# A change to a kernel

A Trainium2 kernel in Tile for eight cores. Each change is traced through the code before it is run; then its result is given, and at the end why.

## The inputs

From the reference program:

~~~python
D_MODEL = 1024
BATCH = 1
SEQ = 1024
DEPTH = 1
N_MIXERS = 3
N_RET = (DEPTH + 2) // N_MIXERS
N_GDN = (DEPTH + 1) // N_MIXERS
N_SSD = DEPTH // N_MIXERS
D_FF = 4 * D_MODEL
NORM_EPS = 1e-6
CONV_K = 4
RET_HEADS = 4
RET_DK = D_MODEL // RET_HEADS
RET_DV = 2 * D_MODEL // RET_HEADS
RET_QK = RET_HEADS * RET_DK
RET_V = RET_HEADS * RET_DV
RET_IN = 2 * RET_QK + 2 * RET_V
RET_CHUNK = 128
RET_ROPE_BASE = 10000.0
GDN_QK_HEADS = 8
GDN_V_HEADS = 16
GDN_DK = 128
GDN_DV = 128
GDN_QK = GDN_QK_HEADS * GDN_DK
GDN_V = GDN_V_HEADS * GDN_DV
GDN_CONV_CH = 2 * GDN_QK + GDN_V
GDN_IN = GDN_CONV_CH + GDN_V + 2 * GDN_V_HEADS
GDN_CHUNK = 64
SSD_D_INNER = 2 * D_MODEL
SSD_HEAD_DIM = 64
SSD_HEADS = SSD_D_INNER // SSD_HEAD_DIM
SSD_GROUPS = 8
SSD_STATE = 128
SSD_CONV_CH = SSD_D_INNER + 2 * SSD_GROUPS * SSD_STATE
SSD_IN = SSD_D_INNER + SSD_CONV_CH + SSD_HEADS
SSD_CHUNK = 128
kernel_name = 'hybrid_ret_gdn_ssd_adaln_trunk'
_drawn_inputs = setup_float32
def setup_float32(seed: int = 0) -> dict:
    key = jax.random.key(0)
    ks = jax.random.split(key, 26)
    def nrm(i, shape, scale):
        return jax.random.normal(ks[i], shape, jnp.float32) * scale
    return {
        'x': nrm(0, (BATCH, SEQ, D_MODEL), 1.0),
        'c': nrm(1, (BATCH, D_MODEL), 1.0),
        'ada_w': nrm(2, (DEPTH, D_MODEL, 6 * D_MODEL), 0.1 * D_MODEL ** -0.5),
        'ada_b': nrm(3, (DEPTH, 6 * D_MODEL), 0.01),
        'norm_mix_g': 1.0 + nrm(4, (DEPTH, D_MODEL), 0.02),
        'norm_mlp_g': 1.0 + nrm(5, (DEPTH, D_MODEL), 0.02),
        'mlp_w1': nrm(6, (DEPTH, D_MODEL, D_FF), D_MODEL ** -0.5),
        'mlp_w2': nrm(7, (DEPTH, D_FF, D_MODEL), D_FF ** -0.5),
        'final_norm_g': 1.0 + nrm(8, (D_MODEL,), 0.02),
        'ret_w_in': nrm(9, (N_RET, D_MODEL, RET_IN), D_MODEL ** -0.5),
        'ret_w_out': nrm(10, (N_RET, RET_V, D_MODEL), RET_V ** -0.5),
        'gdn_w_in': nrm(11, (N_GDN, D_MODEL, GDN_IN), D_MODEL ** -0.5),
        'gdn_conv_w': nrm(12, (N_GDN, CONV_K, GDN_CONV_CH), CONV_K ** -0.5),
        'gdn_A_log': jnp.log(jax.random.uniform(ks[13], (N_GDN, GDN_V_HEADS), jnp.float32, 1.0, 16.0)),
        'gdn_dt_bias': _dt_bias(ks[14], (N_GDN, GDN_V_HEADS)),
        'gdn_norm_g': 1.0 + nrm(15, (N_GDN, GDN_DV), 0.02),
        'gdn_w_out': nrm(16, (N_GDN, GDN_V, D_MODEL), GDN_V ** -0.5),
        'ssd_w_in': nrm(17, (N_SSD, D_MODEL, SSD_IN), D_MODEL ** -0.5),
        'ssd_conv_w': nrm(18, (N_SSD, CONV_K, SSD_CONV_CH), CONV_K ** -0.5),
        'ssd_conv_b': nrm(19, (N_SSD, SSD_CONV_CH), 0.01),
        'ssd_A_log': jnp.log(jax.random.uniform(ks[20], (N_SSD, SSD_HEADS), jnp.float32, 1.0, 16.0)),
        'ssd_dt_bias': _dt_bias(ks[21], (N_SSD, SSD_HEADS)),
        'ssd_D': 1.0 + nrm(22, (N_SSD, SSD_HEADS), 0.1),
        'ssd_norm_g': 1.0 + nrm(23, (N_SSD, SSD_D_INNER), 0.02),
        'ssd_w_out': nrm(24, (N_SSD, SSD_D_INNER, D_MODEL), SSD_D_INNER ** -0.5),
    }
def setup_float32(seed=0):
    import zlib
    import numpy as np
    out = dict(_drawn_inputs(seed))
    spreads = {}
    factors = {'norm_mlp_g': 3.246, 'final_norm_g': 2.986}
    for name, (base, spread) in spreads.items():
        noise = np.random.default_rng([zlib.crc32(name.encode()), seed]).standard_normal(out[name].shape)
        drawn = base * np.exp(spread * noise) if base else spread * noise
        out[name] = __import__('jax').numpy.asarray(drawn.astype(out[name].dtype))
    for name, factor in factors.items():
        out[name] = (out[name] * factor).astype(out[name].dtype)
    return out
def setup_inputs():
    return {k: jnp.asarray(v).astype(jnp.bfloat16) for k, v in setup_float32(0).items()}
~~~

## The kernel

This version passes the check below.

~~~python
from contextlib import ExitStack
import ml_dtypes
import numpy as np
import concourse.bass as bass
import concourse.tile as tile
from concourse import mybir
from concourse.libnrt import get_dma_mask_from_physical, logical_to_physical_core_id
F32 = mybir.dt.float32
BF16 = mybir.dt.bfloat16
ACT = mybir.ActivationFunctionType
ALU = mybir.AluOpType
ENG = mybir.EngineType
GROUPS = [list(range(8))]
D = 1024
S = 1024
NH = 4
DK = 256
DV = 512
FF = 4096
EPS = 1e-6
P = 128
def input_shard_spec():
    return {}
def _tables():
    pos = np.arange(S, dtype=np.float32)
    inv = np.float32(10000.0) ** (-np.linspace(0.0, 1.0, DK // 2, dtype=np.float32))
    ang = pos[None, :] * inv[:, None]
    cs = np.stack([np.cos(ang), np.sin(ang)], 1).astype(np.float32)
    lg = np.log1p(-np.exp2(-5.0 - np.arange(NH))).astype(np.float64)
    s = np.arange(S, dtype=np.float64)
    dec = np.exp((512.0 - s)[None, :] * lg[:, None]) * (DK ** -0.5)
    dec = dec.reshape(NH, 8, P).transpose(0, 2, 1)
    epst = EPS * np.exp(2.0 * (512.0 - s)[None, :] * lg[:, None])
    epst = epst.reshape(NH, 8, P).transpose(1, 2, 0)
    mask = (np.arange(2 * P)[None, :] >= np.arange(P)[:, None]).astype(np.float32)
    return cs, np.ascontiguousarray(dec, np.float32), np.ascontiguousarray(epst, np.float32), mask
def kernel(tc, ins, outs):
    nc = tc.nc
    bf = ml_dtypes.bfloat16
    cs_np, dec, epst, mask = _tables()
    t_cs = nc.inline_tensor(cs_np.astype(bf), "t_cs")
    t_dec = nc.inline_tensor(dec, "t_dec")
    t_eps = nc.inline_tensor(epst, "t_eps")
    t_mask = nc.inline_tensor(mask, "t_mask")
    t_id = nc.inline_tensor(np.eye(P, dtype=np.float32).astype(bf), "t_id")
    out = outs[0].rearrange("o s d -> (o s) d") if len(outs[0].shape) == 3 else outs[0]
    x = ins["x"][0]
    ada_w = ins["ada_w"][0].rearrange("(k p) n -> p k n", p=P)
    w_in = ins["ret_w_in"][0].rearrange("(k p) n -> p k n", p=P)
    w_out = ins["ret_w_out"][0].rearrange("(k p) n -> p k n", p=P)
    w1 = ins["mlp_w1"][0].rearrange("(k p) n -> p k n", p=P)
    w2 = ins["mlp_w2"][0].rearrange("(k p) n -> p k n", p=P)
    with ExitStack() as es:
        es.enter_context(tc.manual_schedule(engines={ENG.PE, ENG.Activation, ENG.DVE, ENG.Pool, ENG.SP}))
        per = es.enter_context(tc.sbuf_pool(name="per", bufs=1))
        wp = es.enter_context(tc.sbuf_pool(name="wp", bufs=1))
        ps = es.enter_context(tc.psum_pool(name="ps", bufs=8))
        def bank(dt=F32):
            return ps.tile([P, 512 if dt == F32 else 1024], dt, name="bk", tag="bk")
        stgc = per.tile([8, P], BF16, name="stgc")
        stgn = per.tile([8, P], BF16, name="stgn")
        stg = per.tile([56, P], BF16, name="stg")
        ident = per.tile([P, P], BF16, name="ident")
        w1_sb = [per.tile([P, 8, 512], BF16, name=f"w1_{g}") for g in range(4)]
        w2_sb = [per.tile([P, 4, D], BF16, name=f"w2_{g}") for g in range(4)]
        xmy = per.tile([P, D], BF16, name="xmy")
        fng = per.tile([P, D], BF16, name="fng")
        dcol = per.tile([P, 8], F32, name="dcol")
        epsc = per.tile([P, NH], F32, name="epsc")
        msk = per.tile([P, 2 * P], F32, name="msk")
        recv0 = per.tile([P, 8, P], BF16, name="recv0")
        recv1 = per.tile([P, 8, 65], F32, name="recv1")
        recv1b = recv1[:].rearrange("p s f -> p (s f)").bitcast(BF16).rearrange("p (s f) -> p s f", s=8)
        vecT = per.tile([P, 64], F32, name="vecT")
        cond = per.tile([P, 8], BF16, name="cond")
        mod1 = per.tile([P, 2], F32, name="mod1")
        mod1a = per.tile([P, 8, 2], F32, name="mod1a")
        mod2 = per.tile([P, 4], F32, name="mod2")
        mod2a = per.tile([P, 8, 4], F32, name="mod2a")
        g1c = per.tile([P, 8], F32, name="g1c")
        s1c = per.tile([P, 8], F32, name="s1c")
        g2c = per.tile([P, 8], F32, name="g2c")
        s2c = per.tile([P, 8], F32, name="s2c")
        gtb = per.tile([P, 16], F32, name="gtb")
        gt1 = per.tile([P, D], BF16, name="gt1")
        gt2 = per.tile([P, D], BF16, name="gt2")
        ssx = per.tile([P, 8], F32, name="ssx")
        rx = per.tile([P, 8], F32, name="rx")
        mhalf = per.tile([P, NH], F32, name="mhalf")
        ones = per.tile([P, 1], BF16, name="ones")
        wo_sb = [wp.tile([P, 4, D], BF16, name=f"wo_{i}", offset=i * 8192) for i in range(4)]
        early = ExitStack()
        ea = early.enter_context(tc.sbuf_pool(name="ea", bufs=1))
        tmp = early.enter_context(tc.sbuf_pool(name="tmp", bufs=1))
        r1 = early.enter_context(tc.sbuf_pool(name="r1", bufs=1))
        r2 = early.enter_context(tc.sbuf_pool(name="r2", bufs=1))
        hT = ea.tile([P, 8, S], BF16, name="hT")
        wx = ea.tile([P, 8, DK], BF16, name="wx")
        wv = ea.tile([P, 8, 256], BF16, name="wv")
        wg = ea.tile([P, 8, 256], BF16, name="wg")
        cs = ea.tile([P, 2, S], BF16, name="cs")
        xr_ = [ea.tile([P, 2, 512], BF16, name=f"xr{h}") for h in range(2)]
        qk = [ea.tile([P, 2, 2, 512], BF16, name=f"qk{h}") for h in range(2)]
        vN = ea.tile([P, 8, 256], BF16, name="vN")
        gT = ea.tile([P, 2, S], BF16, name="gT")
        xs = r1.tile([P, 8, D], BF16, name="xs", offset=0)
        pT = r1.tile([P, 4, 384], BF16, name="pT", offset=0)
        kN = r1.tile([P, 6, DK], BF16, name="kN", offset=3072)
        st = r1.tile([P, 3, 2, 256], BF16, name="st", offset=6144)
        ada1 = r2.tile([P, 8, 256], BF16, name="ada1", offset=0)
        ada2 = r2.tile([P, 8, 512], BF16, name="ada2", offset=4096)
        o2 = r2.tile([P, 2, S], BF16, name="o2", offset=0)
        send0 = r2.tile([P, 8, P], BF16, name="send0", offset=4096)
        send1 = r2.tile([P, 8, 65], F32, name="send1", offset=6144)
        send1b = send1[:].rearrange("p s f -> p (s f)").bitcast(BF16).rearrange("p (s f) -> p s f", s=8)
        loads = []
        def after(ld, other):
            tc.add_manual_dep(
                ld.ins, other.ins.name,
                mybir.DependencyInfo(mybir.DependencyClass.Sync, mybir.DependencyReason.DATA), reason="pace",
            )
        def load(o, i, depth=2, gate=None):
            ld = nc.sync.dma_start(out=o, in_=i)
            if depth and len(loads) >= depth:
                after(ld, loads[-depth])
            if gate is not None:
                after(ld, gate)
            loads.append(ld)
            return ld
        row = lambda ap: ap[tuple(slice(None) for _ in ap.shape)].flatten().rearrange("(r f) -> r f", f=P)
        xrw = x.rearrange("(b p) d -> p b d", p=P)
        nc.gpsimd.dma_start(out=stgc[:, :], in_=row(ins["c"]))
        nc.gpsimd.dma_start(out=stg[0:48, :], in_=row(ins["ada_b"]))
        nc.gpsimd.dma_start(out=stg[48:56, :], in_=row(ins["norm_mix_g"]))
        nc.gpsimd.dma_start(out=stgn[:, :], in_=row(ins["norm_mlp_g"]))
        nc.scalar.dma_start(out=ident[:], in_=t_id[:, :])
        load(xs[:, 0, :], xrw[:, 0, :])
        loads.append(nc.scalar.dma_start(out=xs[:, 1, :], in_=xrw[:, 1, :]))
        pid = nc.sync.partition_id()
        pair = pid // 2
        half = pid % 2
        load(ada1[:], ada_w[:, :, bass.ds(pid * 256, 256)], depth=0)
        load(xs[:, 2, :], xrw[:, 2, :], depth=0)
        load(xs[:, 3, :], xrw[:, 3, :], depth=0)
        load(wv[:, 0:4, :], w_in[:, 0:4, bass.ds(pid * 256 + 2048, 256)], depth=4)
        def load_wo(i, gate=None):
            load(wo_sb[i][:], w_out[:, i * 4 : i * 4 + 4, :], gate=gate)
        def load_w1(f, gate=None):
            load(w1_sb[f][:], w1[:, :, bass.ds(half * 2048 + f * 512, 512)], gate=gate)
        def load_w2(f, gate=None):
            load(w2_sb[f][:], w2[:, bass.ds(half * 16 + f * 4, 4), :], gate=gate)
        nc.vector.memset(ones[:], 1.0)
        nc.vector.memset(mhalf[:], -0.5)
        lut = per.tile([P, 1], F32, name="lut")
        nc.scalar.activation(lut[:], mhalf[:, 0:1], ACT.Silu)
        warm = per.tile([P, P], BF16, name="warm")
        nc.vector.memset(warm[:], 1.0)
        def keep_warm(n):
            pw = bank()
            for _ in range(n):
                nc.tensor.matmul(pw[:, 0:P], lhsT=warm[:], rhs=warm[:], start=True, stop=True)
        def rsq(dst, src, eps, n):
            nc.gpsimd.tensor_scalar(out=dst, in0=src, scalar1=eps, scalar2=None, op0=ALU.add)
            nc.gpsimd.tensor_tensor(out=dst, in0=dst, in1=mhalf[:, 0:n], op=ALU.pow)
        def matvec(dst, w, ncols):
            pm = bank()
            for j in range(ncols):
                for k in range(8):
                    nc.tensor.matmul(
                        pm[:, j : j + 1], lhsT=w[:, k, j * P : (j + 1) * P], rhs=cond[:, k : k + 1],
                        start=(k == 0), stop=(k == 7),
                    )
            return nc.scalar.copy(dst[:], pm[:, 0:ncols])
        coll = ExitStack()
        cc = coll.enter_context(
            tc.collective(
                replica_groups=GROUPS, sems=6,
                shared_outs=[mod1a[:], mod2a[:], qk[0][:], qk[1][:], recv0[:], recv1[:]],
            )
        )
        def allgather(i, dst, src):
            inc = cc.remote_dma_broadcast_einops(dst[:], src[:], remote_sem=cc.sems[i], repeat="R p f -> S p R f")
            cc.wait_inc(cc.sems[i], inc, acquire=[dst[:]])
        tb = {}
        def xsq(i, engs):
            for b in (2 * i, 2 * i + 1):
                jk = tmp.tile([P, D], BF16, name="jk", tag=f"jk{b % 2}")
                if engs[b % 2] == "a":
                    nc.scalar.activation(jk[:], xs[:, b, :], ACT.Square, accum_out=ssx[:, b : b + 1])
                else:
                    nc.vector.scalar_tensor_tensor(
                        out=jk[:], in0=xs[:, b, :], scalar=1.0, in1=xs[:, b, :], op0=ALU.mult, op1=ALU.mult,
                        accum_out=ssx[:, b : b + 1],
                    )
                if i == 0:
                    rsq(rx[:, b : b + 1], ssx[:, b : b + 1], D * EPS, 1)
            if i:
                rsq(rx[:, 2 * i : 2 * i + 2], ssx[:, 2 * i : 2 * i + 2], D * EPS, 2)
        def xscale(i):
            for b in (2 * i, 2 * i + 1):
                nc.vector.tensor_scalar(
                    out=xs[:, b, :], in0=xs[:, b, :], scalar1=rx[:, b : b + 1], scalar2=D ** 0.5,
                    op0=ALU.mult, op1=ALU.mult,
                )
        def xtrans(i):
            tb[i] = [bank(BF16) for _ in range(2)]
            for b in (2 * i, 2 * i + 1):
                for k in range(8):
                    c0 = (k % 4) * 256 + (b % 2) * P
                    nc.tensor.transpose(tb[i][k // 4][:, c0 : c0 + P], xs[:, b, k * P : (k + 1) * P], ident[:])
        def xevac(i):
            for k in range(8):
                src = tb[i][k // 4][:, (k % 4) * 256 : (k % 4 + 1) * 256]
                dst = hT[:, k, i * 256 : (i + 1) * 256]
                if k < 4:
                    nc.vector.tensor_scalar(
                        out=dst, in0=src, scalar1=g1c[:, k : k + 1], scalar2=s1c[:, k : k + 1],
                        op0=ALU.mult, op1=ALU.add,
                    )
                else:
                    nc.scalar.activation(dst, src, ACT.Identity, bias=s1c[:, k : k + 1], scale=g1c[:, k : k + 1])
        def x_banks():
            return [bank(), bank()]
        def x_mm(pq, lo, n):
            for par in range(2):
                c0 = lo % 512
                for k in range(8):
                    nc.tensor.matmul(
                        pq[par][:, c0 : c0 + n], lhsT=wx[:, k, par::2], rhs=hT[:, k, lo : lo + n],
                        start=(k == 0), stop=(k == 7),
                    )
        def x_evac(pq):
            eo = []
            for par in range(2):
                e = tmp.tile([P, 512], BF16, name=f"eo{par}", tag=f"eo{par}")
                nc.scalar.copy(e[:], pq[par][:])
                eo.append(e)
            return eo
        def rope(hf, eo):
            ts = slice(hf * 512, (hf + 1) * 512)
            e, o = eo
            t1 = tmp.tile([P, 512], BF16, name="t1", tag="t1")
            t2 = tmp.tile([P, 512], BF16, name="t2", tag="t2")
            t3 = tmp.tile([P, 512], BF16, name="t3", tag="t3")
            t4 = tmp.tile([P, 512], BF16, name="t4", tag="t4")
            nc.vector.tensor_mul(out=t1[:], in0=e[:], in1=cs[:, 0, ts])
            nc.vector.tensor_mul(out=t2[:], in0=o[:], in1=cs[:, 1, ts])
            nc.vector.tensor_sub(out=xr_[hf][:, 0, :], in0=t1[:], in1=t2[:])
            nc.vector.tensor_mul(out=t3[:], in0=e[:], in1=cs[:, 1, ts])
            nc.vector.tensor_mul(out=t4[:], in0=o[:], in1=cs[:, 0, ts])
            return nc.vector.tensor_add(out=xr_[hf][:, 1, :], in0=t3[:], in1=t4[:])
        def exchange(hf):
            sem = cc.sems[2 + hf]
            inc = 0
            for arm in tc.SwitchCoreId([ENG.Pool], n=128):
                pnc, rid = arm.pa.pnc, arm.pa.rid
                inc = 0
                for to in (pnc ^ 1, pnc):
                    mask = get_dma_mask_from_physical(int(arm), int(arm) - pnc + to)
                    inc += bin(mask).count("1")
                    cc.remote_dma(
                        qk[hf][:, pnc % 2, :, :], xr_[hf][:], remote_sem=sem, pid=to, routing_id=rid,
                        dma_engine_mask=mask,
                    )
            cc.wait_inc(sem, inc, acquire=[qk[hf][:]])
        def proj_v(b):
            pv2 = bank()
            for i in range(2):
                for k in range(8):
                    nc.tensor.matmul(
                        pv2[:, i * 256 : (i + 1) * 256], lhsT=hT[:, k, (b + i) * P : (b + i + 1) * P], rhs=wv[:, k, :],
                        start=(k == 0), stop=(k == 7),
                    )
            nc.scalar.copy(vN[:, b : b + 2, :].rearrange("p b f -> p (b f)"), pv2[:])
        def proj_g(m, hf):
            ts = slice(hf * 512, (hf + 1) * 512)
            pg = bank()
            for k in range(8):
                nc.tensor.matmul(
                    pg[:], lhsT=wg[:, k, m * P : (m + 1) * P], rhs=hT[:, k, ts], start=(k == 0), stop=(k == 7)
                )
            nc.scalar.activation(gT[:, m, ts], pg[:], ACT.Silu)
        xsq(0, "av")
        pv = bank(BF16)
        keep_warm(24)
        nc.tensor.transpose(pv[:, 0:8], stgc[:, :], ident[0:8, 0:8])
        nc.scalar.activation(cond[:], pv[:, 0:8], ACT.Silu)
        keep_warm(16)
        got1 = matvec(mod1, ada1, 2)
        pv = bank(BF16)
        nc.tensor.transpose(pv[:, 0:56], stg[:, :], ident[0:56, 0:56])
        allgather(0, mod1a, mod1)
        load(wv[:, 4:8, :], w_in[:, 4:8, bass.ds(pid * 256 + 2048, 256)], depth=0, gate=got1)
        load(wx[:], w_in[:, :, bass.ds((pid % 2) * 1024 + pair * 256, 256)], depth=0)
        load(xs[:, 4:6, :], xrw[:, 4:6, :], depth=3)
        load(xs[:, 6:8, :], xrw[:, 6:8, :], depth=3)
        load(wg[:], w_in[:, :, bass.ds(pid * 256 + 4096, 256)])
        load(cs[:], t_cs[:, :, :])
        load(ada2[:], ada_w[:, :, bass.ds(pid * 512 + 2048, 512)])
        load(dcol[:], t_dec[bass.ds(pair, 1), :, :].rearrange("o p j -> (o p) j"), depth=3)
        load(epsc[:], t_eps[bass.ds(pid, 1), :, :].rearrange("o p j -> (o p) j"), depth=4)
        load(msk[:], t_mask[:, :], depth=5)
        load(xmy[:], x[bass.ds(pid * P, P), :], depth=6)
        load(fng[:], ins["final_norm_g"][:].partition_broadcast(P), depth=6)
        for i in range(4):
            load_wo(i)
        load_w1(0)
        load(w1_sb[1][:, 0:4, :], w1[:, 0:4, bass.ds(half * 2048 + 512, 512)])
        xscale(0)
        nc.vector.tensor_copy(out=vecT[:, 0:56], in_=pv[:, 0:56])
        xtrans(0)
        xsq(1, "aa")
        keep_warm(14)
        m1 = mod1a[:].rearrange("p r j -> p (r j)")
        nc.vector.tensor_add(out=g1c[:], in0=m1[:, 8:16], in1=vecT[:, 8:16])
        nc.vector.tensor_add(out=s1c[:], in0=m1[:, 0:8], in1=vecT[:, 0:8])
        nc.vector.scalar_tensor_tensor(
            out=g1c[:], in0=g1c[:], scalar=1.0, in1=vecT[:, 48:56], op0=ALU.add, op1=ALU.mult
        )
        xevac(0)
        pv0 = [bank(), bank()]
        for k in range(8):
            for b in range(2):
                nc.tensor.matmul(
                    pv0[b][:, 0:256], lhsT=hT[:, k, b * P : (b + 1) * P], rhs=wv[:, k, :],
                    start=(k == 0), stop=(k == 7),
                )
        for b in range(2):
            nc.scalar.copy(vN[:, b, :], pv0[b][:, 0:256])
        xscale(1)
        xtrans(1)
        xevac(1)
        xsq(2, "av")
        pq = x_banks()
        x_mm(pq, 0, 256)
        proj_v(2)
        x_mm(pq, 256, 256)
        eo = x_evac(pq)
        xscale(2)
        xtrans(2)
        xsq(3, "av")
        xevac(2)
        proj_g(0, 0)
        pv = bank(BF16)
        nc.tensor.transpose(pv[:, 0:8], stgn[:, :], ident[0:8, 0:8])
        nc.vector.tensor_copy(out=vecT[:, 56:64], in_=pv[:, 0:8])
        matvec(mod2, ada2, 4)
        allgather(1, mod2a, mod2)
        xscale(3)
        xtrans(3)
        xevac(3)
        rope(0, eo)
        exchange(0)
        proj_g(1, 0)
        pq = x_banks()
        x_mm(pq, 512, 512)
        eo = x_evac(pq)
        m2 = mod2a[:].rearrange("p r j -> p (r j)")
        nc.vector.tensor_add(out=gtb[:, 0:8], in0=m2[:, 0:8], in1=vecT[:, 16:24])
        nc.vector.tensor_add(out=s2c[:], in0=m2[:, 8:16], in1=vecT[:, 24:32])
        nc.vector.tensor_add(out=g2c[:], in0=m2[:, 16:24], in1=vecT[:, 32:40])
        nc.vector.tensor_add(out=gtb[:, 8:16], in0=m2[:, 24:32], in1=vecT[:, 40:48])
        nc.vector.scalar_tensor_tensor(
            out=g2c[:], in0=g2c[:], scalar=1.0, in1=vecT[:, 56:64], op0=ALU.add, op1=ALU.mult
        )
        nc.vector.tensor_scalar(out=g2c[:], in0=g2c[:], scalar1=D ** 0.5, scalar2=None, op0=ALU.mult)
        def gate_bc(gi):
            gbc = tmp.tile([P, 8, P], BF16, name="gbc", tag=f"gbc{gi}")
            nc.vector.tensor_copy(out=gbc[:], in_=gtb[:, gi * 8 : gi * 8 + 8].unsqueeze(2).to_broadcast([P, 8, P]))
            return gbc
        def gate_row(gbc, gt):
            for n in range(2):
                pgt = bank()
                for k in range(4):
                    nc.tensor.matmul(
                        pgt[:, k * P : (k + 1) * P], lhsT=gbc[:, n * 4 + k, :], rhs=ident[:], start=True, stop=True
                    )
                nc.scalar.activation(gt[:, n * 512 : (n + 1) * 512], pgt[:], ACT.Copy, bias=1.0)
        def k_trans(js):
            pk = bank(BF16)
            for i, j in enumerate(js):
                for c in range(2):
                    nc.tensor.transpose(
                        pk[:, i * DK + c * P : i * DK + (c + 1) * P], qk[j // 4][:, 1, c, (j % 4) * P : (j % 4 + 1) * P],
                        ident[:],
                    )
            for i, j in enumerate(js):
                nc.scalar.activation(kN[:, j, :], pk[:, i * DK : (i + 1) * DK], ACT.Copy, scale=dcol[:, j : j + 1])
        def scores(ch):
            pp = bank()
            hf = ch // 2
            for i in range(2):
                kj = (ch % 2) * 2 + i
                for c in range(2):
                    nc.tensor.matmul(
                        pp[:, i * 256 : i * 256 + 256 - i * P], lhsT=qk[hf][:, 1, c, kj * P : (kj + 1) * P],
                        rhs=qk[hf][:, 0, c, kj * P : (ch % 2 + 1) * 256], start=(c == 0), stop=(c == 1),
                    )
            for i in range(2):
                cs_ = slice(i * 256, i * 256 + 256 - i * P)
                nc.vector.scalar_tensor_tensor(
                    out=pT[:, ch, cs_], in0=pp[:, cs_], scalar=dcol[:, 2 * ch + i : 2 * ch + i + 1],
                    in1=msk[:, 0 : 256 - i * P], op0=ALU.mult, op1=ALU.mult,
                )
        def state_add(ch):
            pst = bank()
            for c in range(2):
                for j in (2 * ch, 2 * ch + 1):
                    nc.tensor.matmul(
                        pst[:, c * 256 : (c + 1) * 256], lhsT=kN[:, j, c * P : (c + 1) * P], rhs=vN[:, j, :],
                        start=(j == 2 * ch), stop=(j == 2 * ch + 1),
                    )
            new = st[:, ch, :, :].rearrange("p c f -> p (c f)")
            if ch == 0:
                nc.scalar.copy(new, pst[:])
            else:
                nc.vector.tensor_add(out=new, in0=pst[:], in1=st[:, ch - 1, :, :].rearrange("p c f -> p (c f)"))
        def pv_mm(m, hf, split=False):
            ms = slice(m * P, (m + 1) * P)
            po = bank()
            def evac(src, lo, n):
                mul = nc.vector.tensor_mul(
                    out=snd[m][:, lo // P : (lo + n) // P, 0:P],
                    in0=src.rearrange("p (b t) -> p b t", t=P),
                    in1=gT[:, m, lo : lo + n].rearrange("p (b t) -> p b t", t=P),
                )
                nc.scalar.activation(o2[:, m, lo : lo + n], src, ACT.Square)
                return mul
            for ch in (2 * hf, 2 * hf + 1):
                c0 = (ch % 2) * 256
                if split and ch % 2:
                    evac(po[:, 0:256], hf * 512, 256)
                    po = bank()
                nc.tensor.matmul(
                    po[:, c0 : c0 + 256], lhsT=vN[:, 2 * ch, ms], rhs=pT[:, ch, 0:256], start=True, stop=False
                )
                nc.tensor.matmul(
                    po[:, c0 + P : c0 + 256], lhsT=vN[:, 2 * ch + 1, ms], rhs=pT[:, ch, 256:384],
                    start=False, stop=(ch == 0),
                )
                for c in range(2 if ch else 0):
                    nc.tensor.matmul(
                        po[:, c0 : c0 + 256], lhsT=st[:, ch - 1, c, ms], rhs=qk[hf][:, 0, c, c0 : c0 + 256],
                        start=False, stop=(c == 1),
                    )
            if split:
                return evac(po[:, 256:512], hf * 512 + 256, 256)
            return evac(po[:], hf * 512, 512)
        gbc0 = gate_bc(0)
        rope(1, eo)
        exchange(1)
        gbc1 = gate_bc(1)
        proj_v(4)
        gate_row(gbc0, gt1)
        proj_v(6)
        gate_row(gbc1, gt2)
        nc.vector.tensor_scalar(out=fng[:], in0=fng[:], scalar1=D ** 0.5, scalar2=None, op0=ALU.mult)
        def wo_gate(ks, eng):
            for k in ks:
                w = wo_sb[k // 4][:, k % 4, :]
                eng.tensor_mul(out=w, in0=w, in1=gt1[:])
        k_trans((0, 1, 2, 3))
        scores(0)
        scores(1)
        wo_gate((0, 2, 4), nc.vector)
        wo_gate((14, 9, 11), nc.gpsimd)
        proj_g(0, 1)
        state_add(0)
        k_trans((4, 5))
        scores(2)
        scores(3)
        state_add(1)
        snd = (send0[:], send1b)
        rcv = (recv0[:], recv1b)
        def a2a(i, dst, src):
            inc = cc.remote_dma_broadcast_einops(
                dst[:], src[:], remote_sem=cc.sems[i], rearrange="R p S f -> S p R f"
            )
            cc.wait_inc(cc.sems[i], inc, acquire=[dst[:]])
        state_add(2)
        pv_mm(0, 0)
        m0 = pv_mm(0, 1, True)
        wo_gate((6, 8, 10), nc.vector)
        a2a(4, recv0, send0)
        load(w1_sb[1][:, 4:8, :], w1[:, 4:8, bass.ds(half * 2048 + 512, 512)], depth=0, gate=m0)
        load(w1_sb[2][:, 0:4, :], w1[:, 0:4, bass.ds(half * 2048 + 1024, 512)], depth=0)
        wo_gate((13, 15), nc.gpsimd)
        proj_g(1, 1)
        pv_mm(1, 0)
        pv_mm(1, 1, True)
        wo_gate((12,), nc.vector)
        py = [[None] * 2 for h in range(NH)]
        def oproj(h, n, m):
            if m == 0:
                py[h][n] = bank()
            for R in (2 * h, 2 * h + 1):
                k = R * 2 + m
                nc.tensor.matmul(
                    py[h][n][:], lhsT=rcv[m][:, R, 0:P], rhs=wo_sb[k // 4][:, k % 4, n * 512 : (n + 1) * 512],
                    start=(m == 0 and R == 2 * h), stop=(m == 1 and R == 2 * h + 1),
                )
        oproj(0, 0, 0)
        oproj(0, 1, 0)
        pss = bank()
        for b in range(8):
            for m in range(2):
                nc.tensor.matmul(
                    pss[:, b : b + 1], lhsT=o2[:, m, b * P : (b + 1) * P], rhs=ones[:], start=(m == 0), stop=(m == 1)
                )
        sent = nc.vector.tensor_copy(out=send1[:, :, 64], in_=pss[:, 0:8])
        a2a(5, recv1, send1)
        wo_gate((1, 3, 5), nc.vector)
        coll.close()
        aslot = nc.scalar.partition_id() % 2
        aother = 1 - aslot
        early.close()
        load(w1_sb[2][:, 4:8, :], w1[:, 4:8, bass.ds(half * 2048 + 1024, 512)], depth=0, gate=sent)
        load(w1_sb[3][:], w1[:, :, bass.ds(half * 2048 + 1536, 512)], depth=0)
        for f in range(8):
            load(
                w2_sb[f // 2][:, f % 2 * 2 : f % 2 * 2 + 2, :], w2[:, bass.ds(half * 16 + f * 2, 2), :],
                depth=2 if f < 2 or f > 4 else 3,
            )
        late = es.enter_context(tc.sbuf_pool(name="late", bufs=1, reuse_waits="tile"))
        ltmp = es.enter_context(tc.sbuf_pool(name="ltmp", bufs=2, reuse_waits="tile"))
        x1 = late.tile([P, D], F32, name="x1")
        hn = late.tile([P, D], BF16, name="hn")
        h2T = late.tile([P, 8, 129], BF16, name="h2T")
        h2r = late.tile([P, 8, P], BF16, name="h2r")
        rrow = late.tile([P, P], BF16, name="rrow")
        bcol = late.tile([P, 16], F32, name="bcol")
        onesq = late.tile([P, P], BF16, name="onesq")
        dgr = late.tile([P, P], BF16, name="dgr")
        rr = late.tile([P, NH], F32, name="rr")
        sx = late.tile([P, 16], F32, name="sx")
        aT = [late.tile([P, 2, 4, P], BF16, name=f"aT{g}") for g in range(4)]
        z = [late.tile([P, D], BF16, name=f"z{i}") for i in range(2)]
        zr = [late.tile([P, D], BF16, name=f"zr{i}") for i in range(2)]
        u = [late.tile([P, D], F32, name=f"u{i}") for i in range(2)]
        ob = late.tile([P, D], BF16, name="ob")
        fb = late.tile([P, 896], BF16, name="fb")
        fl = late.tile([P, 65], F32, name="fl")
        oa = late.tile([P, 4, D], BF16, name="oa")
        ol = late.tile([P, 4, D], BF16, name="ol")
        rl = late.tile([P, 4, 65], F32, name="rl")
        rlb = rl[:].rearrange("p s f -> p (s f)").bitcast(BF16).rearrange("p (s f) -> p s f", s=4)
        nc.gpsimd.memset(onesq[:], 1.0)
        nc.gpsimd.tensor_copy(out=h2T[:, :, P], in_=s2c[:])
        fin = ExitStack()
        cc = fin.enter_context(
            tc.collective(
                replica_groups=GROUPS, sems=12,
                shared_outs=[h2r[:], zr[0][:], zr[1][:], oa[:], ol[:], rl[:]],
            )
        )
        def pair_send(sends):
            for arm in tc.SwitchCoreId([ENG.Pool], n=128):
                pnc = arm.pa.pnc
                for sem, own, dst, src in sends:
                    to = pnc if own else pnc ^ 1
                    cc.remote_dma(
                        dst(pnc % 2), src, remote_sem=cc.sems[sem], pid=to, routing_id=arm.pa.rid,
                        dma_engine_mask=get_dma_mask_from_physical(int(arm), int(arm) - pnc + to),
                    )
        PAIR_INC = 16
        for h, n in ((1, 0), (2, 0), (3, 0), (1, 1)):
            oproj(h, n, 0)
        rv = recv1[:, :, 64].rearrange("p (h s) -> p h s", h=4)
        nc.vector.tensor_add(out=rr[:], in0=rv[:, :, 0], in1=rv[:, :, 1])
        nc.vector.scalar_tensor_tensor(
            out=rr[:], in0=rr[:], scalar=1.0 / DV, in1=epsc[:], op0=ALU.mult, op1=ALU.add
        )
        wo_gate((7,), nc.vector)
        for h in range(0, NH, 2):
            nc.gpsimd.tensor_tensor(out=rr[:, h : h + 2], in0=rr[:, h : h + 2], in1=mhalf[:, 0:2], op=ALU.pow)
        NS = [slice(0, 512), slice(512, 1024)]
        def x1_add(h, n):
            ns = NS[n]
            oproj(h, n, 1)
            if (h, n) == (0, 1):
                t0 = ltmp.tile([P, 512], F32, name="t0", tag="t0")
                nc.scalar.activation(t0[:], py[h][n][:], ACT.Copy, scale=rr[:, 0:1])
                nc.gpsimd.tensor_tensor(out=x1[:, ns], in0=t0[:], in1=xmy[:, ns], op=ALU.add)
            else:
                step = 256 if (h, n) == (NH - 1, 1) else 512
                for lo in range(0, 512, step):
                    cs_ = slice(n * 512 + lo, n * 512 + lo + step)
                    nc.vector.scalar_tensor_tensor(
                        out=(hn if h == NH - 1 else x1)[:, cs_], in0=py[h][n][:, lo : lo + step],
                        scalar=rr[:, h : h + 1], in1=(xmy if h == 0 else x1)[:, cs_], op0=ALU.mult, op1=ALU.add,
                    )
        def x1_sq(n):
            jk2 = ltmp.tile([P, 512], BF16, name="jk2", tag="jk2")
            nc.scalar.activation(jk2[:], hn[:, NS[n]], ACT.Square, accum_out=sx[:, n : n + 1])
        def x1_trans(n, q):
            pt = bank(BF16)
            for i in range(2):
                k = n * 4 + q * 2 + i
                nc.tensor.transpose(pt[:, i * P : (i + 1) * P], hn[:, k * P : (k + 1) * P], ident[:])
            for i in range(2):
                k = n * 4 + q * 2 + i
                src = pt[:, i * P : (i + 1) * P]
                if n == 1:
                    nc.vector.tensor_scalar(
                        out=h2T[:, k, 0:P], in0=src, scalar1=g2c[:, k : k + 1], scalar2=None, op0=ALU.mult
                    )
                else:
                    nc.scalar.activation(h2T[:, k, 0:P], src, ACT.Copy, scale=g2c[:, k : k + 1])
        def raw0_mm(ks):
            for k in ks:
                for j in range(4):
                    nc.tensor.matmul(
                        raw0b[j][:, 0:129], lhsT=w1_sb[0][:, k, j * P : (j + 1) * P], rhs=h2T[:, k, :],
                        start=(k == 0), stop=(k == 7),
                    )
        x1_add(0, 0)
        x1_add(0, 1)
        oproj(2, 1, 0)
        for h, n in ((1, 0), (2, 0), (1, 1), (3, 0)):
            x1_add(h, n)
        oproj(3, 1, 0)
        x1_add(2, 1)
        x1_trans(0, 0)
        x1_trans(0, 1)
        x1_add(3, 1)
        raw0b = [bank() for _ in range(4)]
        raw0_mm((0, 1))
        x1_trans(1, 0)
        raw0_mm((2, 3))
        x1_trans(1, 1)
        x1_sq(0)
        x1_sq(1)
        raw0_mm(range(4, 8))
        nc.vector.scalar_tensor_tensor(
            out=sx[:, 2:3], in0=sx[:, 0:1], scalar=D * EPS, in1=sx[:, 1:2], op0=ALU.add, op1=ALU.add
        )
        nc.gpsimd.tensor_tensor(out=sx[:, 2:3], in0=sx[:, 2:3], in1=mhalf[:, 0:1], op=ALU.pow)
        nc.vector.tensor_scalar(out=dgr[:], in0=ident[:], scalar1=sx[:, 2:3], scalar2=None, op0=ALU.mult)
        h2n = late.tile([P, 8, P], BF16, name="h2n")
        def normalise():
            pr = bank()
            nc.tensor.matmul(pr[:, 0:P], lhsT=onesq[:], rhs=dgr[:], start=True, stop=True)
            nc.vector.tensor_copy(out=rrow[:], in_=pr[:, 0:P])
            pt = [bank(), bank()]
            for kk in range(8):
                nc.tensor.matmul(
                    pt[kk // 4][:, (kk % 4) * P : (kk % 4 + 1) * P], lhsT=hn[:, kk * P : (kk + 1) * P], rhs=dgr[:],
                    start=True, stop=True,
                )
            for kk in range(8):
                src = pt[kk // 4][:, (kk % 4) * P : (kk % 4 + 1) * P]
                if kk < 4:
                    nc.vector.tensor_scalar(
                        out=h2n[:, kk, :], in0=src, scalar1=g2c[:, kk : kk + 1], scalar2=s2c[:, kk : kk + 1],
                        op0=ALU.mult, op1=ALU.add,
                    )
                else:
                    nc.scalar.activation(
                        h2n[:, kk, :], src, ACT.Identity, bias=s2c[:, kk : kk + 1], scale=g2c[:, kk : kk + 1]
                    )
        def mlp1_raw(g, between=None):
            b3, b1 = bank(), bank()
            pf = [b3, b3, b3, b1]
            col = [0, 129, 258, 0]
            for i, (j, k) in enumerate((j, k) for j in range(4) for k in range(8)):
                if i == 8 and between is not None:
                    between()
                nc.tensor.matmul(
                    pf[j][:, col[j] : col[j] + 129], lhsT=w1_sb[g][:, k, j * P : (j + 1) * P], rhs=h2T[:, k, :],
                    start=(k == 0), stop=(k == 7),
                )
            return [(j, n, pf[j][:, 0 : n * 129].rearrange("p (j t) -> p j t", t=129)) for j, n in ((0, 3), (3, 1))]
        def act_raw(g, parts):
            q = ltmp.tile([P, 4, P], F32, name="q", tag="q")
            rl_t = ltmp.tile([P, 4, P], BF16, name="rl_t", tag="rl_t")
            for j, n, src in parts:
                nc.vector.tensor_copy(out=bcol[:, g * 4 + j : g * 4 + j + n], in_=src[:, :, P])
                nc.vector.tensor_mul(
                    out=q[:, j : j + n, :], in0=src[:, :, 0:P],
                    in1=rrow[:].unsqueeze(1).to_broadcast([P, n, P]),
                )
            for j in range(4):
                nc.scalar.activation(
                    rl_t[:, j, :], q[:, j, :], ACT.Relu, bias=bcol[:, g * 4 + j : g * 4 + j + 1]
                )
            square(g, aslot, rl_t)
        def square(g, slot, rl_t):
            nc.scalar.activation(
                aT[g][:, bass.ds(slot, 1), :, :].rearrange("p o j t -> p (o j t)"),
                rl_t[:].rearrange("p j t -> p (j t)"), ACT.Square,
            )
        def mlp1(g, src, slot):
            pf = bank()
            for j in range(4):
                for k in range(8):
                    nc.tensor.matmul(
                        pf[:, j * P : (j + 1) * P], lhsT=w1_sb[g][:, k, j * P : (j + 1) * P], rhs=src[:, k, :],
                        start=(k == 0), stop=(k == 7),
                    )
            rl_t = ltmp.tile([P, 4, P], BF16, name="rl_t", tag="rl_t")
            nc.scalar.activation(rl_t[:].rearrange("p j t -> p (j t)"), pf[:], ACT.Relu)
            square(g, slot, rl_t)
        def fold(q, ks, eng):
            for k in ks:
                eng.tensor_mul(out=w2_sb[q][:, k, :], in0=w2_sb[q][:, k, :], in1=gt2[:])
        raw0 = [(j, 1, raw0b[j][:, 0:129].rearrange("p (j t) -> p j t", t=129)) for j in range(4)]
        raw1 = mlp1_raw(1, normalise)
        act_raw(0, raw0)
        pair_send([(0, False, lambda p: h2r[:], h2n[:])])
        cc.wait_inc(cc.sems[0], PAIR_INC, acquire=[h2r[:]])
        act_raw(1, raw1)
        fold(0, (0, 1), nc.vector)
        fold(2, (2, 3), nc.gpsimd)
        fold(3, (2, 3), nc.gpsimd)
        mlp1(2, h2n, aslot)
        fold(0, (2, 3), nc.vector)
        mlp1(3, h2n, aslot)
        fold(1, (0, 1, 2), nc.vector)
        mlp1(0, h2r, aother)
        fold(1, (3,), nc.vector)
        fold(2, (0,), nc.vector)
        mlp1(1, h2r, aother)
        fold(2, (1,), nc.vector)
        fold(3, (0, 1), nc.vector)
        mlp1(2, h2r, aother)
        mlp1(3, h2r, aother)
        def mlp2(i, a, b):
            y = bank()
            for k in range(16):
                nc.tensor.matmul(
                    y[:, 0 : b - a], lhsT=aT[k // 4][:, i, k % 4, :], rhs=w2_sb[k // 4][:, k % 4, a:b],
                    start=(k == 0), stop=(k == 15),
                )
            zc = nc.scalar.copy(z[i][:, a:b], y[:, 0 : b - a])
            nc.vector.tensor_add(out=u[i][:, a:b], in0=y[:, 0 : b - a], in1=hn[:, a:b])
            return zc
        def zsend(i, a, b, sem):
            pair_send([(sem, False, lambda p: zr[i][:, a:b], z[i][:, a:b])])
            cc.wait_inc(cc.sems[sem], PAIR_INC, acquire=[zr[i][:, a:b]])
        def xadd(i, a, b):
            nc.vector.tensor_add(out=u[i][:, a:b], in0=u[i][:, a:b], in1=zr[i][:, a:b])
        def xsum(i, a, b, c):
            jk3 = ltmp.tile([P, 512], BF16, name="jk3", tag="jk2")
            nc.scalar.activation(jk3[:, 0 : b - a], u[i][:, a:b], ACT.Square, accum_out=sx[:, c : c + 1])
        def xfull(i, a, b, c):
            xadd(i, a, b)
            xsum(i, a, b, c)
        def gain(dst, i, a, b):
            nc.vector.tensor_mul(out=dst, in0=u[i][:, a:b], in1=fng[:, a:b])
        def to_first(arm, sem, dst, src, local=None):
            rank = arm.logical % 8
            here = int(arm) % 128
            root = logical_to_physical_core_id(arm.logical - rank, arm.node_id_4)
            cc.remote_dma(
                dst, src, remote_sem=cc.sems[sem], pid=root % 8, routing_id=arm.pa.rid,
                dma_engine_mask=get_dma_mask_from_physical(here, root),
                local_sem=None if local is None else cc.sems[local],
            )
        def incs(arm, ranks):
            phys = [logical_to_physical_core_id(arm.logical + r, arm.node_id_4) for r in ranks]
            root = logical_to_physical_core_id(arm.logical, arm.node_id_4)
            return sum(bin(get_dma_mask_from_physical(p, root)).count("1") for p in phys)
        def store_even(arm, sem, ranks, gate=None):
            cc.wait_inc(cc.sems[sem], incs(arm, ranks), acquire=[oa[:, r // 2, :] for r in ranks])
            for r in ranks:
                st = nc.sync.dma_start(out=out[r * P : (r + 1) * P, :], in_=oa[:, r // 2, :])
                if gate is not None:
                    after(st, gate)
        for c, (a, b) in enumerate(((0, 512), (512, 1024))):
            mlp2(0, a, b)
            zsend(0, a, b, 2 + c)
            xfull(0, a, b, 3 + c)
            if c == 0:
                gain(ob[:, a:b], 0, a, b)
        nc.vector.scalar_tensor_tensor(
            out=sx[:, 4:5], in0=sx[:, 3:4], scalar=D * EPS, in1=sx[:, 4:5], op0=ALU.add, op1=ALU.add
        )
        nc.gpsimd.tensor_tensor(out=sx[:, 4:5], in0=sx[:, 4:5], in1=mhalf[:, 0:1], op=ALU.pow)
        nc.scalar.activation(ob[:, 0:512], ob[:, 0:512], ACT.Copy, scale=sx[:, 4:5])
        nc.vector.scalar_tensor_tensor(
            out=ob[:, 512:1024], in0=u[0][:, 512:1024], scalar=sx[:, 4:5], in1=fng[:, 512:1024],
            op0=ALU.mult, op1=ALU.mult,
        )
        for arm in tc.SwitchCoreId([ENG.Pool, ENG.SP], n=256):
            rank = arm.logical % 8
            if rank == 0:
                cc.wait_entry_barrier(synchronizes=[oa[:]])
                nc.sync.dma_start(out=out[0:P, :], in_=ob[:])
            elif rank % 2 == 0:
                to_first(arm, 11 if rank == 2 else 4, oa[:, rank // 2, :], ob[:], local=10)
        mlp2(1, 0, 512)
        zsend(1, 0, 512, 5)
        xfull(1, 0, 512, 5)
        gain(fb[:, 0:512], 1, 0, 512)
        nc.vector.tensor_scalar(out=sx[:, 8:9], in0=sx[:, 5:6], scalar1=D * EPS, scalar2=None, op0=ALU.add)
        for arm in tc.SwitchCoreId([ENG.Pool, ENG.SP], n=256):
            if arm.logical % 2:
                to_first(arm, 8, ol[:, arm.logical % 8 // 2, 0:512], fb[:, 0:512], local=10)
            elif arm.logical % 8 == 0:
                store_even(arm, 11, (2,))
        mlp2(1, 512, 896)
        zsend(1, 512, 896, 6)
        last = mlp2(1, 896, 1024)
        zsend(1, 896, 1024, 7)
        for arm in tc.SwitchCoreId([ENG.Pool, ENG.SP], n=256):
            if arm.logical % 8 == 0:
                store_even(arm, 4, (4, 6), last)
        xfull(1, 512, 896, 6)
        xfull(1, 896, 1024, 7)
        gain(fb[:, 512:896], 1, 512, 896)
        nc.vector.scalar_tensor_tensor(
            out=sx[:, 9:10], in0=sx[:, 6:7], scalar=sx[:, 8:9], in1=sx[:, 7:8], op0=ALU.add, op1=ALU.add
        )
        for arm in tc.SwitchCoreId([ENG.Pool], n=256):
            if arm.logical % 2:
                to_first(arm, 8, ol[:, arm.logical % 8 // 2, 512:896], fb[:, 512:896], local=10)
        nc.gpsimd.tensor_tensor(out=fl[:, 64:65], in0=sx[:, 9:10], in1=mhalf[:, 0:1], op=ALU.pow)
        gain(fl[:, 0:64].bitcast(BF16), 1, 896, 1024)
        for arm in tc.SwitchCoreId([ENG.Pool, ENG.SP, ENG.DVE, ENG.Activation], n=256):
            rank = arm.logical % 8
            root = logical_to_physical_core_id(arm.logical - rank, arm.node_id_4)
            n_eng = bin(get_dma_mask_from_physical(int(arm) % 128, root)).count("1")
            if rank % 2:
                to_first(arm, 9, rl[:, rank // 2, :], fl[:], local=10)
                cc.wait_inc(cc.sems[10], 3 * n_eng, acquire_for_writing=[fb[:], fl[:]], block_collective=True)
            elif rank:
                cc.wait_inc(cc.sems[10], n_eng, acquire_for_writing=[ob[:]], block_collective=True)
            else:
                cc.wait_inc(cc.sems[8], 2 * incs(arm, (1, 3, 5, 7)), acquire=[ol[:]])
                cc.wait_inc(cc.sems[9], incs(arm, (1, 3, 5, 7)), acquire=[rl[:]])
                for i in range(4):
                    r = 2 * i + 1
                    nc.vector.tensor_scalar(
                        out=ol[:, i, 0:896], in0=ol[:, i, 0:896], scalar1=rl[:, i, 64:65], scalar2=None, op0=ALU.mult
                    )
                    nc.scalar.activation(ol[:, i, 896:1024], rlb[:, i, 0:P], ACT.Copy, scale=rl[:, i, 64:65])
                    nc.sync.dma_start(out=out[r * P : (r + 1) * P, :], in_=ol[:, i, :])
        fin.close()
~~~

## The check

Each version is built for the chip and then run in the instruction-level simulator with its race detector on. The run must end, and the outputs must be finite and agree with the reference within bounds. A version can fail by a data race, a semaphore race, a deadlock, NaN or inf, wrong values, a read of memory that it has not written, or a refusal by the build. The simulator fills memory that was never written with NaN and refuses most reads of bytes that still belong to an earlier tile. Tile gives a tile its slot at its first write; tiles of one tag take their slots in the order in which the code first writes them, while other ready work may be reordered; a deadlock over slots is found when the kernel is built.

## Change 1, to the kernel above

~~~diff
--- before.py
+++ after.py
@@ -536,7 +536,9 @@
         aT = [late.tile([P, 2, 4, P], BF16, name=f"aT{g}") for g in range(4)]
         z = [late.tile([P, D], BF16, name=f"z{i}") for i in range(2)]
         zr = [late.tile([P, D], BF16, name=f"zr{i}") for i in range(2)]
-        u = [late.tile([P, D], F32, name=f"u{i}") for i in range(2)]
+        u = [late.tile([P, D], BF16, name=f"u{i}") for i in range(2)]
+        hn2 = late.tile([P, 2, D], BF16, name="hn2")
+        ob1 = late.tile([P, D], BF16, name="ob1")
         ob = late.tile([P, D], BF16, name="ob")
         fb = late.tile([P, 896], BF16, name="fb")
         fl = late.tile([P, 65], F32, name="fl")
@@ -545,6 +547,7 @@
         rl = late.tile([P, 4, 65], F32, name="rl")
         rlb = rl[:].rearrange("p s f -> p (s f)").bitcast(BF16).rearrange("p (s f) -> p s f", s=4)
         nc.gpsimd.memset(onesq[:], 1.0)
+        nc.gpsimd.memset(hn2[:], 0.0)
         nc.gpsimd.tensor_copy(out=h2T[:, :, P], in_=s2c[:])
         fin = ExitStack()
         cc = fin.enter_context(
@@ -724,6 +727,7 @@
         fold(3, (0, 1), nc.vector)
         mlp1(2, h2r, aother)
         mlp1(3, h2r, aother)
+        nc.scalar.copy(hn2[:, bass.ds(aslot, 1), :].rearrange("p o d -> p (o d)"), hn[:])
         def mlp2(i, a, b):
             y = bank()
             for k in range(16):
@@ -731,14 +735,12 @@
                     y[:, 0 : b - a], lhsT=aT[k // 4][:, i, k % 4, :], rhs=w2_sb[k // 4][:, k % 4, a:b],
                     start=(k == 0), stop=(k == 15),
                 )
-            zc = nc.scalar.copy(z[i][:, a:b], y[:, 0 : b - a])
-            nc.vector.tensor_add(out=u[i][:, a:b], in0=y[:, 0 : b - a], in1=hn[:, a:b])
-            return zc
+            return nc.vector.tensor_add(out=z[i][:, a:b], in0=y[:, 0 : b - a], in1=hn2[:, i, a:b])
         def zsend(i, a, b, sem):
             pair_send([(sem, False, lambda p: zr[i][:, a:b], z[i][:, a:b])])
             cc.wait_inc(cc.sems[sem], PAIR_INC, acquire=[zr[i][:, a:b]])
         def xadd(i, a, b):
-            nc.vector.tensor_add(out=u[i][:, a:b], in0=u[i][:, a:b], in1=zr[i][:, a:b])
+            nc.vector.tensor_add(out=u[i][:, a:b], in0=z[i][:, a:b], in1=zr[i][:, a:b])
         def xsum(i, a, b, c):
             jk3 = ltmp.tile([P, 512], BF16, name="jk3", tag="jk2")
             nc.scalar.activation(jk3[:, 0 : b - a], u[i][:, a:b], ACT.Square, accum_out=sx[:, c : c + 1])
@@ -793,8 +795,9 @@
         xfull(1, 0, 512, 5)
         gain(fb[:, 0:512], 1, 0, 512)
         nc.vector.tensor_scalar(out=sx[:, 8:9], in0=sx[:, 5:6], scalar1=D * EPS, scalar2=None, op0=ALU.add)
+        SENDERS = (3, 5, 7)
         for arm in tc.SwitchCoreId([ENG.Pool, ENG.SP], n=256):
-            if arm.logical % 2:
+            if arm.logical % 8 in SENDERS:
                 to_first(arm, 8, ol[:, arm.logical % 8 // 2, 0:512], fb[:, 0:512], local=10)
             elif arm.logical % 8 == 0:
                 store_even(arm, 11, (2,))
@@ -806,33 +809,39 @@
             if arm.logical % 8 == 0:
                 store_even(arm, 4, (4, 6), last)
         xfull(1, 512, 896, 6)
-        xfull(1, 896, 1024, 7)
         gain(fb[:, 512:896], 1, 512, 896)
+        nc.vector.tensor_add(out=sx[:, 8:9], in0=sx[:, 8:9], in1=sx[:, 6:7])
+        xadd(1, 896, 1024)
+        jk4 = ltmp.tile([P, P], BF16, name="jk4", tag="jk4")
         nc.vector.scalar_tensor_tensor(
-            out=sx[:, 9:10], in0=sx[:, 6:7], scalar=sx[:, 8:9], in1=sx[:, 7:8], op0=ALU.add, op1=ALU.add
+            out=jk4[:], in0=u[1][:, 896:1024], scalar=1.0, in1=u[1][:, 896:1024], op0=ALU.mult, op1=ALU.mult,
+            accum_out=sx[:, 7:8],
         )
         for arm in tc.SwitchCoreId([ENG.Pool], n=256):
-            if arm.logical % 2:
+            if arm.logical % 8 in SENDERS:
                 to_first(arm, 8, ol[:, arm.logical % 8 // 2, 512:896], fb[:, 512:896], local=10)
+        nc.vector.tensor_add(out=sx[:, 9:10], in0=sx[:, 7:8], in1=sx[:, 8:9])
         nc.gpsimd.tensor_tensor(out=fl[:, 64:65], in0=sx[:, 9:10], in1=mhalf[:, 0:1], op=ALU.pow)
         gain(fl[:, 0:64].bitcast(BF16), 1, 896, 1024)
+        flb = fl[:].bitcast(BF16)
+        def finish_rows(dst, r, main, end, scale):
+            nc.vector.tensor_scalar(out=dst[:, 0:896], in0=main, scalar1=scale, scalar2=None, op0=ALU.mult)
+            nc.scalar.activation(dst[:, 896:1024], end, ACT.Copy, scale=scale)
+            nc.sync.dma_start(out=out[r * P : (r + 1) * P, :], in_=dst)
         for arm in tc.SwitchCoreId([ENG.Pool, ENG.SP, ENG.DVE, ENG.Activation], n=256):
             rank = arm.logical % 8
             root = logical_to_physical_core_id(arm.logical - rank, arm.node_id_4)
             n_eng = bin(get_dma_mask_from_physical(int(arm) % 128, root)).count("1")
-            if rank % 2:
+            if rank in SENDERS:
                 to_first(arm, 9, rl[:, rank // 2, :], fl[:], local=10)
                 cc.wait_inc(cc.sems[10], 3 * n_eng, acquire_for_writing=[fb[:], fl[:]], block_collective=True)
-            elif rank:
+            elif rank and rank % 2 == 0:
                 cc.wait_inc(cc.sems[10], n_eng, acquire_for_writing=[ob[:]], block_collective=True)
-            else:
-                cc.wait_inc(cc.sems[8], 2 * incs(arm, (1, 3, 5, 7)), acquire=[ol[:]])
-                cc.wait_inc(cc.sems[9], incs(arm, (1, 3, 5, 7)), acquire=[rl[:]])
-                for i in range(4):
-                    r = 2 * i + 1
-                    nc.vector.tensor_scalar(
-                        out=ol[:, i, 0:896], in0=ol[:, i, 0:896], scalar1=rl[:, i, 64:65], scalar2=None, op0=ALU.mult
-                    )
-                    nc.scalar.activation(ol[:, i, 896:1024], rlb[:, i, 0:P], ACT.Copy, scale=rl[:, i, 64:65])
-                    nc.sync.dma_start(out=out[r * P : (r + 1) * P, :], in_=ol[:, i, :])
+            elif rank == 0:
+                finish_rows(ob1[:], 1, fb[:], flb[:, 0:P], fl[:, 64:65])
+                cc.wait_inc(cc.sems[8], 2 * incs(arm, SENDERS), acquire=[ol[:]])
+                cc.wait_inc(cc.sems[9], incs(arm, SENDERS), acquire=[rl[:]])
+                for r in SENDERS:
+                    i = r // 2
+                    finish_rows(ol[:, i, :], r, ol[:, i, 0:896], rlb[:, i, 0:P], rl[:, i, 64:65])
         fin.close()
~~~

### Trace

1. Hunks in diff order.
- `u` becomes BF16 (4096 B per partition less). New in `late`: `hn2` [P,2,D] BF16 (4096 B) and `ob1` (2048 B).
- A Pool `memset` zeroes `hn2`.
- A ScalarE copy puts `hn` into `hn2` at slot `aslot`.
- `mlp2` has one VectorE add, `z = y + hn2[:, i]`. The ScalarE copy and the `u` write are gone, and the returned handle is now a VectorE instruction.
- `xadd` reads `z` and `zr`.
- `SENDERS = (3, 5, 7)`: rank 1 no longer sends to the first core (semaphores 8, 9, 10).
- The last sum of squares moves to VectorE: `sx` columns 6 to 9 and new tag `jk4`.
- `finish_rows` is new. Rank 0 also finishes rows of r = 1 from its own `fb` and `fl`, through `ob1`.

2. Space. `per` is about 80,974 B and `wp` 32,768 B. The new `late` comes to about 61,364 B, and `ltmp` to 2 × (2048 + 1024 + 2048 + 1024 + 256) = 12,800 B. That is about 187.9 kB of the roughly 208 KiB (212,992 B) that the Trainium skill's SBUF page leaves usable. The margin is about 25 kB, so small-tile padding does not matter.

3. Who writes `hn2` before its first read? `nc.gpsimd.memset(hn2[:], 0.0)` fills both slots, then `nc.scalar.copy(hn2[:, bass.ds(aslot, 1), :]...` fills one. `aslot` is built from `nc.scalar.partition_id() % 2`, so the register belongs to the engine that uses it. The output has the same rearranged form as the write of `aT` in `square`: [P,1024] out, [P,1024] in. Pool to ScalarE is write after write on one tile, and ScalarE to VectorE is read after write; Tile tracks both. `hn` is complete by then, since `x1_add(3, 1)` is its last writer. No byte of `hn2` is unwritten.

4. Could the early `memset` stall Pool for ever over bytes of the closed early pools? It stands after `coll.close()` and `early.close()`. The last early users (`pss` over `o2`, the multiplies by `gT`, the send of `send1`) are all traced earlier, and none of them needs a Pool instruction after the memset. `onesq` was already a late tile first written by Pool at this place. No cycle is visible.

5. Arithmetic by core. On core 0, `aslot` = 0: `z[0]` = y0 + hn(0) and `z[1]` = y1 + 0. On core 1: `z[0]` = y0' + 0 and `z[1]` = y1' + hn(1). After the exchange, core 0 has `u[0]` = y0 + hn(0) + y0' and `u[1]` = y1 + y1' + hn(1). The residual is counted once, and both cores now hold both token blocks. Before, core 0's `u[1]` carried the wrong residual; now it is rank 1's row block, which is what `finish_rows(ob1[:], 1, ...)` needs. The pairing rests on `pnc ^ 1` matching logical parity, as does the slot choice in `exchange`. On ranks 2 and 3 the sums have the same form.

6. Rounding. `z` was already BF16 for the peer's half. Now the own half plus residual is also BF16, and so is `u`. That adds two roundings of at most about 2^-9 relative before the last gain. The squares accumulate into F32 `sx`, so the norm averages the error over 1024 columns. The output is BF16 itself. The bound is not printed, but errors of a few tenths of a percent are of the output's own rounding order.

7. `mlp2` operands: VectorE reads one PSUM operand (`y`) and one SBUF operand, and writes BF16 to SBUF. That is legal: the skill's PSUM page allows one PSUM tensor input. Removing the ScalarE reader leaves one reader per bank, so there is one access fewer to order.

8. `z` against its sends. Chunk 0:512 is written, then sent, and chunk 512:1024 goes to other columns. `xadd` only reads `z` while a send also reads it. For `i` = 1 the ranges 0:512, 512:896 and 896:1024 are disjoint. `zr` is acquired by `wait_inc` before each `xadd`. Every column of `u` is now first written by `xadd`; `xsum` and `gain` follow it.

9. The handle `last`: `after(st, gate)` makes an SP store in rank 0's arm wait for a VectorE add. Ahead of it on VectorE stand adds that need semaphores 2, 3 and 5 from the peer, whose sends do not depend on rank 0's stores. `pv_mm` also hands a VectorE handle to `load` through `m0`, so the type fits. No loop.

10. The `sx` chain. Column 8 = `sx5` + D·EPS, then `sx8 += sx6` after ScalarE's `xsum`. `xadd(1, 896, 1024)` feeds the `scalar_tensor_tensor` with `accum_out=sx[:, 7:8]`, and column 9 = `sx7 + sx8`. Is column 7 accumulated onto an unset value? `xsq` uses the same two multiplies into a never-cleared `ssx` column, so the accumulator output replaces it. The skill's VectorE page warns that a statistic read by the next VectorE op without a semaphore is stale; these are tile dependencies, which Tile waits on. `sx9` = ss(0:512) + ss(512:896) + ss(896:1024) + D·EPS, the same total as before. `jk4` is a [P,128] tile with its own tag, one use.

11. Semaphores at the first core. Sem 8 gets two sends from each of ranks 3, 5 and 7, and the wait is `2 * incs(arm, SENDERS)`. Sem 9 gets one from each. Sem 10 on a sender gets three local completions, 512 + 896 + `fl`, against `3 * n_eng`. Sem 11 and sem 4 are untouched. Rank 1 sends nothing, so it has no `fb` or `fl` transfer to drain; its arm falls through all three branches: not in `SENDERS`, odd, not 0. Even ranks 2, 4 and 6 keep their `n_eng` wait. Counts agree.

12. Slot 0 of `ol` and `rl` is no longer written. Who reads it? The loop gives i = 1, 2, 3 only. `acquire=[ol[:]]` names slot 0 but moves no data, and `oa[:, 0]` was already unwritten under `shared_outs`. No NaN is read.

13. Rank 0's new reads. `fb[:, 0:512]` and `fb[:, 512:896]` come from VectorE gains run on every core. `fl[:, 64:65]` is Pool's `pow`, and `fl[:, 0:64]` holds 128 BF16 values, so `flb[:, 0:P]` covers exactly those bytes. VectorE writes `ob1` 0:896, ScalarE 896:1024, and SP stores all 1024 columns. All four engines are in the arm's list. The shape [P,896] matches `fb`. Row block 1 is stored once, blocks 3, 5, 7 once each. In place on `ol` the input equals the output exactly, not a partial overlap.

14. `ob1` is first written inside an arm. Its bytes may lie over early tiles whose release is a wait inside that arm. The releases were due long before, and VectorE and ScalarE have passed many late tiles. How the builder places such a wait is not in the printed lines; nothing shown makes it unsatisfiable.

15. Weighing. No certain fault was met. The lesser risks are the slot of `ob1` taken inside an arm and the BF16 residual. The riskiest new access is rank 0's read of `fb` and `fl` as rank 1's rows. It is closed by `z = y + hn2[:, i]` with the zeroed other slot, which makes `u[1]` right on both cores, and by the gains and the `pow` that run outside any arm. The forecast is that the version passes.

Verdict before the run: it passes the check (chance of passing: 80 in 100).

### Result

The version passed the check.

## Why change 1 passed

A near version was refused by the build:

~~~text
AssertionError: tensor_scalar on nc.gpsimd: op0=add and op1=pow must each be one of bypass, add, subtract, mult, max, min, is_equal, is_gt, is_ge, is_le, is_lt, the Pool engine's TENSOR_SCALAR op set (neuron-cc: NCC_IXCG966 "Instruction engine check failed (Pool)"; a bit-vector op pair is a Vector-engine-only form there, NCC_IBIR766). not_equal and the bit-vector ops run on nc.vector.tensor_scalar; divide, pow, mod and abs_max on neither engine's tensor_scalar
~~~

From that version to this one:

~~~diff
--- before.py
+++ after.py
@@ -821,7 +821,6 @@
             if arm.logical % 8 in SENDERS:
                 to_first(arm, 8, ol[:, arm.logical % 8 // 2, 512:896], fb[:, 512:896], local=10)
-        nc.gpsimd.tensor_scalar(
-            out=fl[:, 64:65], in0=sx[:, 7:8], scalar1=sx[:, 8:9], scalar2=mhalf[:, 0:1], op0=ALU.add, op1=ALU.pow
-        )
+        nc.vector.tensor_add(out=sx[:, 9:10], in0=sx[:, 7:8], in1=sx[:, 8:9])
+        nc.gpsimd.tensor_tensor(out=fl[:, 64:65], in0=sx[:, 9:10], in1=mhalf[:, 0:1], op=ALU.pow)
         gain(fl[:, 0:64].bitcast(BF16), 1, 896, 1024)
         flb = fl[:].bitcast(BF16)
~~~

The easiest place to break is the final inverse square root that rank 0 and the senders use. This version forms the total with `nc.vector.tensor_add(out=sx[:, 9:10], in0=sx[:, 7:8], in1=sx[:, 8:9])`. Pool then raises it with the kept line `nc.gpsimd.tensor_tensor(out=fl[:, 64:65], in0=sx[:, 9:10], in1=mhalf[:, 0:1], op=ALU.pow)`.

The near version fused both into one `nc.gpsimd.tensor_scalar` with `op0=ALU.add, op1=ALU.pow`, and the build refused it. The message supplies the deciding rule: each op of Pool's tensor_scalar must be in a listed set. `add` is listed and `pow` is not, and neither engine's tensor_scalar takes `pow`. `tensor_tensor` with `pow` on Pool is another instruction, which the passing kernel already uses in `rsq`.

The values hold too. Column 8 already carries `sx5` + D·EPS + `sx6`, and column 7 receives the last 128 columns' squares through `accum_out`, so column 9 is the full sum. `fl[:, 64:65]` is written on every core before the last switch. Rank 0 therefore reads its own written `fb` and `fl` in `finish_rows(ob1[:], 1, fb[:], flb[:, 0:P], fl[:, 64:65])`. The version passed in the simulator; it was not run on a chip.

The trace in hindsight. The forecast was right. Steps 10 and 13 decided it: the total in column 9, and rank 0's read of `fb` and `fl` that every core writes. The space sums of step 2 recount exactly: 80,974 + 32,768 + 61,364 + 12,800 = 187,906 B.

One step is false in a number: step 6 puts a BF16 rounding at no more than about 2^-9 relative, but a format with eight significant bits rounds by up to about 2^-8, or 0.39 percent. That still fits the step's "few tenths of a percent", so its conclusion stands. One gap also remains: step 13 names "Pool's `pow`" without asking which Pool instruction may carry it, and that is the point the near version failed on. Step 14 rested on builder behaviour that is not printed; the pass settles that the build accepts `ob1` first written inside an arm. The rounding doubt of step 6 is settled for these inputs only.

To carry over. When a Pool add and power are fused or split, check each ALU op against the set that the particular Pool instruction accepts: the message bars `pow` from tensor_scalar, while this passing code uses it in `tensor_tensor`.
